# A change to a kernel

A Trainium2 kernel in Tile. Each change is traced through the code before it is run; then its result is given, and at the end why.

## The inputs

From the reference program:

~~~python
D_MODEL = 2048
BATCH = 1
SEQ = 256
DEPTH = 1
D_MIX = D_MODEL
GM_GROUPS = 8
GM_DIM = 128
GM_WIDTH = GM_GROUPS * GM_DIM
CHUNK = 128
NA_HEADS = 16
HEAD_DIM = 64
NA_WIDTH = NA_HEADS * HEAD_DIM
IN_WIDTH = 2 * GM_WIDTH + 3 * NA_WIDTH
GRID_W = 64
NA_ROWS = 8
NA_COLS = 16
N_KEYS = 128
N_EXPERTS = N_KEYS * N_KEYS
PEER_HEADS = 8
PEER_QDIM = 256
PEER_QHALF = PEER_QDIM // 2
PEER_TOPK = 16
PEER_CHUNK = 128
ALPHA = (2.0 * DEPTH) ** 0.25
BETA = (8.0 * DEPTH) ** -0.25
LN_EPS = 1e-5
kernel_name = "hymba_gmlp_natten_peer_deepnorm"
_first_inputs = setup_inputs
_narrow_inputs = setup_inputs
~~~

The reference program's inputs, by name, type and shape:

~~~text
x: float32 [1, 256, 2048]
w_in: float32 [1, 2048, 5120]
b_in: float32 [1, 5120]
v_norm_g: float32 [1, 1024]
v_norm_b: float32 [1, 1024]
w_spatial: float32 [1, 8, 128, 128]
b_spatial: float32 [1, 8, 128]
rpb: float32 [1, 16, 15, 31]
w_out: float32 [1, 2048, 2048]
b_out: float32 [1, 2048]
ln1_g: float32 [1, 2048]
ln1_b: float32 [1, 2048]
peer_wq: float32 [1, 2048, 2048]
peer_subkeys: float32 [1, 8, 2, 128, 128]
peer_u: float32 [1, 16384, 2048]
peer_v: float32 [1, 16384, 2048]
ln2_g: float32 [1, 2048]
ln2_b: float32 [1, 2048]
~~~

## The kernel

This version passes the check below. Parts that the changes do not touch are left out, as marked.

~~~python
from contextlib import ExitStack
import numpy as np
import concourse.bass as bass
import concourse.tile as tile
from concourse import mybir
from concourse._compat import with_exitstack
F32 = mybir.dt.float32
F32R = mybir.dt.float32r
I32 = mybir.dt.int32
U32 = mybir.dt.uint32
AF = mybir.ActivationFunctionType
OP = mybir.AluOpType
AX = mybir.AxisListType
P = 128
T = 256
D = 2048
KD = D // P
GRP = 8
NH = 16
HD = 64
PH = 8
TK = 16
NKEY = 128
ALPHA = 2.0 ** 0.25
EPS = 1e-5
LOW = -3.0e38
RAW_BUFS = 4
LOOK = 4
V_ORDER = list(range(64, 128)) + list(range(64))
HEAD = 3
KEPT = 8
class Unit:
    __slots__ = ("mm", "pre", "post", "early", "dest")
    def __init__(self, mm, pre=None, post=None, early=None, dest=None):
        self.mm, self.pre, self.post, self.early, self.dest = mm, pre, post, early, dest
@with_exitstack
def tile_encoder_block(ctx: ExitStack, tc: tile.TileContext, a, out):
    nc = tc.nc
    vec, act, pool, pe = nc.vector, nc.scalar, nc.gpsimd, nc.tensor
    const = ctx.enter_context(tc.tile_pool(name="const", bufs=1))
    xsp = ctx.enter_context(tc.tile_pool(name="xsp", bufs=1))
    rawp = ctx.enter_context(tc.tile_pool(name="rawp", bufs=RAW_BUFS))
    hlp = ctx.enter_context(tc.tile_pool(name="hlp", bufs=LOOK + 1))
    dram = ctx.enter_context(tc.tile_pool(name="dram", bufs=1, space=bass.MemoryType.DRAM))
    psp = ctx.enter_context(tc.tile_pool(name="psp", bufs=1, space=bass.MemoryType.PSUM))
    ctx.enter_context(tc.manual_schedule())
    def bank(i):
        return psp.tile([P, 512], F32, name=f"bank{i}", tag=f"bank{i}")
    def const_tile(shape, name, dt=F32):
        return const.tile(shape, dt, name=name, tag=name)
    def load_const(name, shape, src):
        t = const_tile(shape, name)
        pool.dma_start(t, src)
        return t
    def row_bcast(ap1d, n):
        return bass.AP(tensor=ap1d.tensor, offset=ap1d.offset, ap=[[0, P], [1, n]])
    loads, units = [], []
    def add_stream(src, us):
        assert len(us) == 2 * src.shape[0]
        for r in range(src.shape[0]):
            loads.append(src[r])
        units.extend(us)
    state = dict(split=0, mm=0, load=0)
    raws, HL = {}, {}
    lanes = {}
    posts = []
    def emit_load():
        r = state["load"]
        if r >= len(loads):
            return
        t = rawp.tile([P, 1024], F32, name="raw", tag="raw")
        nc.sync.dma_start(t, loads[r])
        raws[r] = t
        state["load"] += 1
    def emit_split():
        n = state["split"]
        if n >= len(units):
            return
        if units[n].early:
            units[n].early()
        r, h = divmod(n, 2)
        raw = raws[r][:, h * 512:(h + 1) * 512]
        if units[n].dest:
            H, L = units[n].dest()
        else:
            H = hlp.tile([P, 512], F32R, name="H", tag="H")
            L = hlp.tile([P, 512], F32R, name="L", tag="L")
        act.activation(H, raw, AF.Copy)
        vec.tensor_tensor(L, raw, H.bitcast(F32), op=OP.subtract)
        HL[n] = (H, L)
        state["split"] += 1
        if h == 1:
            del raws[r]
            emit_load()
    def step_lanes():
        for key in list(lanes):
            q = lanes[key]
            while q:
                try:
                    next(q[0])
                    break
                except StopIteration:
                    q.pop(0)
            if not q:
                del lanes[key]
    def add_bg(key, gen):
        lanes.setdefault(key, []).append(gen)
    def drain_lanes():
        while lanes:
            step_lanes()
    def flush_posts():
        now = posts[:]
        del posts[:]
        for f in now:
            f()
    def run_units(upto):
        while state["mm"] < upto:
            while state["split"] <= state["mm"] + LOOK and state["split"] < len(units):
                emit_split()
            n = state["mm"]
            u = units[n]
            if u.pre:
                u.pre()
            H, L = HL.pop(n)
            if u.mm:
                u.mm(H, L)
            flush_posts()
            if u.post:
                posts.append(u.post)
            state["mm"] += 1
            step_lanes()
    xs = {}
    def new_x():
        xs["H"] = xsp.tile([P, KD, T], F32R, name="xH", tag="xH")
        xs["L"] = xsp.tile([P, KD, T], F32R, name="xL", tag="xL")
    new_x()
    def stationary_units(bank_of, finish):
        st = {}
        us = []
        for j in range(4):
            def pre(j=j):
                if j == 0:
                    st["ps"] = bank_of()
            def mm(H, L, j=j):
                ps = st["ps"][:, :T]
                for i in range(4):
                    k = 4 * j + i
                    h, l = H[:, i * P:(i + 1) * P], L[:, i * P:(i + 1) * P]
                    pe.matmul(ps, lhsT=h, rhs=xs["H"][:, k, :], start=k == 0, stop=False)
                    pe.matmul(ps, lhsT=h, rhs=xs["L"][:, k, :], start=False, stop=False)
                    pe.matmul(ps, lhsT=l, rhs=xs["H"][:, k, :], start=False, stop=k == KD - 1)
            us.append(Unit(mm, pre=pre, post=(lambda: finish(st.pop("ps"))) if j == 3 else None))
        return us
    def moving_unit(sH, sL, dst, first, last, tbs=(0, 1)):
        def mm(H, L):
            for tb in tbs:
                h, l, ps = sH(tb), sL(tb), dst(tb)
                pe.matmul(ps, lhsT=h, rhs=H, start=first, stop=False)
                pe.matmul(ps, lhsT=l, rhs=H, start=False, stop=False)
                pe.matmul(ps, lhsT=h, rhs=L, start=False, stop=last)
        return mm
    pre_stack = ExitStack()
    prem = pre_stack.enter_context(tc.tile_pool(name="prem", bufs=1))
    mixH = prem.tile([P, KD, T], F32R, name="mixH")
    mixL = prem.tile([P, KD, T], F32R, name="mixL")
    res = prem.tile([P, 2, D], F32, name="res")
    q_stack = ExitStack()
    preq = q_stack.enter_context(tc.tile_pool(name="preq", bufs=1))
    qT = preq.tile([P, GRP, T], F32, name="qT")
    kT = preq.tile([P, GRP, T], F32, name="kT")
    val = preq.tile([P, 2, 1024], F32, name="val")
    vg = preq.tile([P, 2, 1024], F32, name="vg")
    uT = preq.tile([P, GRP, T], F32, name="uT")
    wsT = preq.tile([P, GRP, P], F32, name="wsT")
    bsb = preq.tile([P, GRP, P], F32, name="bsb")
    vng = preq.tile([P, 1024], F32, name="vng")
    vnb = preq.tile([P, 1024], F32, name="vnb")
    rr = {"n": 0}
    free_banks = [0, 1, 2, 7]
    def next_bank():
        i = free_banks[rr["n"] % 4]
        rr["n"] += 1
        return bank(i)
    def q_finish(b):
        def f(ps):
            vec.tensor_scalar(qT[:, b, :], ps[:, :T], binT[:, b:b + 1], HD ** -0.5, op0=OP.add, op1=OP.mult)
        return f
    def k_finish(b):
        def f(ps):
            vec.tensor_scalar(kT[:, b, :], ps[:, :T], binT[:, 8 + b:9 + b], None, op0=OP.add)
            if b == 0:
                add_bg("att1", pause(4))
            for h in range(2):
                add_bg("att%d" % h, attention(h, 2 * b + h))
        return f
    def u_finish(b):
        def f(ps):
            act.activation(uT[:, b, :], ps[:, :T], AF.Gelu, bias=binT[:, 16 + b:17 + b], scale=1.0)
        return f
    def moving_units(cg, dest, after):
        st = {}
        us = []
        def fin():
            for tb in range(2):
                vec.tensor_tensor(dest(tb), st[tb], st["b"], op=OP.add)
            if after:
                after()
        for k in range(KD):
            def pre(k=k):
                if k == 0:
                    st[0], st[1] = next_bank(), next_bank()
                    st["b"] = preq.tile([P, 512], F32, name="brow", tag="brow", bufs=1)
                    nc.sync.dma_start(st["b"], row_bcast(a["b_row"][cg], 512))
# ... lines 214 to 219 left out
    def ln_scale(st, n):
        mv = const.tile([P, 2], F32, name="mv", tag="mv", bufs=2)
        vec.bn_aggr(mv, st[:, :n, :])
        sd = const.tile([P, 1], F32, name="sd", tag="sd", bufs=2)
        act.activation(sd, mv[:, 1:2], AF.Sqrt, bias=epst, scale=1.0)
        rs = const.tile([P, 1], F32, name="rs", tag="rs", bufs=2)
        vec.reciprocal(rs, sd)
        return mv, rs
    att_stack = ExitStack()
    attp = att_stack.enter_context(tc.tile_pool(name="attp", bufs=2))
    biases = {}
    def load_bias(h):
        if h < NH and h not in biases:
            t = attp.tile([P, 2, T], F32, name="abias", tag="abias", bufs=3)
            nc.sync.dma_start(t, a["bias"][h])
            biases[h] = t
    def attention(lane, h):
# ... lines 237 to 245 left out
        s2 = attp.tile([P, 2, T], F32, name="s2", tag="s2")
        mx = attp.tile([P, 2], F32, name="mx", tag="mx")
        sm = attp.tile([P, 2], F32, name="sm", tag="sm")
# ... lines 249 to 251 left out
        nm = attp.tile([P, 2], F32, name="nm", tag="nm")
# ... lines 253 to 259 left out
        rc = attp.tile([P, 2], F32, name="rc", tag="rc")
# ... lines 261 to 269 left out
        pT = attp.tile([P, 2, T], F32, name="pT", tag="pT")
# ... lines 271 to 279 left out
        vec.tensor_tensor(mixL[o:o + HD, GRP + j, :], pv[o:o + HD, :T],
                          mixH[o:o + HD, GRP + j, :].bitcast(F32), op=OP.subtract)
    def pause(n):
        for _ in range(n):
            yield
    def v_norm():
        for tb in range(2):
# ... lines 287 to 289 left out
        mr = []
        for tb in range(2):
            st = const.tile([P, 2, 6], F32, name="bst", tag="bst", bufs=2)
# ... lines 293 to 296 left out
        for tb in range(2):
# ... lines 298 to 308 left out
    def spatial(g):
        ps = bank(5 + g % 2)
        for n in range(2):
            pe.matmul(ps[:, n * P:(n + 1) * P], lhsT=vg[:, n, g * P:(g + 1) * P], rhs=wsT[:, g, :],
                      start=True, stop=True)
        yield
        sv = attp.tile([P, 2, P], F32, name="sv", tag="sv")
        vec.tensor_tensor(sv, ps[:, :T].rearrange("p (n q) -> p n q", n=2),
                          bsb[:, None, g, :].to_broadcast([P, 2, P]), op=OP.add)
        mx = attp.tile([P, T], F32, name="mixraw", tag="mixraw")
        vec.tensor_tensor(mx, sv.rearrange("p n q -> p (n q)"), uT[:, g, :], op=OP.mult)
        yield
        act.activation(mixH[:, g, :], mx, AF.Copy)
        yield
        vec.tensor_tensor(mixL[:, g, :], mx, mixH[:, g, :].bitcast(F32), op=OP.subtract)
        yield
    mixps = {}
    def wout_units(dcs):
        us = []
        for k in range(KD):
            for dc in dcs:
                def pre(k=k, dc=dc):
                    if k == 0:
                        for tb in range(2):
                            mixps[tb, dc] = bank((0, 1, 2, 7, 3, 4, 5, 6)[dc * 2 + tb])
                us.append(Unit(
                    moving_unit(lambda tb, k=k: mixH[:, k, tb * P:(tb + 1) * P],
                                lambda tb, k=k: mixL[:, k, tb * P:(tb + 1) * P],
                                lambda tb, dc=dc: mixps[tb, dc], k == 0, k == KD - 1),
                    pre=pre, post=(lambda dc=dc: add_bg("mix", mix_done(dc))) if k == KD - 1 else None))
        return us
    def mix_done(dc):
        for tb in range(2):
            s = res[:, tb, dc * 512:(dc + 1) * 512]
            vec.tensor_tensor(s, mixps[tb, dc], s, op=OP.add)
            yield
            vec.bn_stats(x1st[tb][:, dc, :], s)
            yield
    x1st = {}
    scores = {}
    top = {}
    def wq_finish(b):
        def f(ps):
            qs = topp.tile([P, T], F32, name="qs", tag="qs", bufs=2)
            act.activation(qs, ps[:, :T], AF.Copy)
            def later():
                yield
                sp = bank(6)
                for tb in range(2):
                    pe.matmul(sp[:, tb * P:(tb + 1) * P], lhsT=qs[:, tb * P:(tb + 1) * P], rhs=subT[:, b, :],
                              start=True, stop=True)
                yield
                act.activation(scores["s"][:, :, b, :], sp[:, :T].rearrange("p (t n) -> p t n", t=2), AF.Copy)
                if b % 2 == 1:
                    for tb in range(2):
                        add_bg("topk", topk(tb, b // 2))
                if b == 15:
                    add_bg("topk", gates())
                yield
            add_bg("score", later())
        return f
    def topk(tb, h):
        tv = topp.tile([P, 2, TK], F32, name="tv", tag="tv", bufs=2)
        ti = topp.tile([P, 2, TK], U32, name="ti", tag="ti", bufs=2)
        tif = topp.tile([P, 2, TK], F32, name="tif", tag="tif", bufs=2)
        for p in range(2):
            s = scores["s"][:, tb, 2 * h + p, :]
            s2 = topp.tile([P, NKEY], F32, name="s2k", tag="s2k", bufs=2)
            vec.max(tv[:, p, 0:8], s)
            vec.max_index(ti[:, p, 0:8], tv[:, p, 0:8], s)
            vec.match_replace(out=s2, in_to_replace=tv[:, p, 0:8], in_values=s, imm_value=LOW)
            yield
            vec.max(tv[:, p, 8:16], s2)
            vec.max_index(ti[:, p, 8:16], tv[:, p, 8:16], s2)
            yield
        vec.tensor_copy(tif, ti)
        cand = topp.tile([P, TK, TK], F32, name="cand", tag="cand", bufs=2)
        vec.tensor_tensor(cand, tv[:, 0, :, None].to_broadcast([P, TK, TK]),
                          tv[:, 1, None, :].to_broadcast([P, TK, TK]), op=OP.add)
        yield
        cf = cand.rearrange("p a b -> p (a b)")
        cand2 = topp.tile([P, TK * TK], F32, name="cand2", tag="cand2", bufs=2)
        best = top["best"][:, tb, h, :]
        pos = topp.tile([P, TK], U32, name="pos", tag="pos", bufs=2)
        vec.max(best[:, 0:8], cf)
        vec.max_index(pos[:, 0:8], best[:, 0:8], cf)
        yield
        vec.match_replace(out=cand2, in_to_replace=best[:, 0:8], in_values=cf, imm_value=LOW)
        vec.max(best[:, 8:16], cand2)
        yield
        vec.max_index(pos[:, 8:16], best[:, 8:16], cand2)
        pp = topp.tile([P, 2, TK], U32, name="pp", tag="pp", bufs=2)
        vec.tensor_scalar(pp[:, 0, :], pos, 4, None, op0=OP.logical_shift_right)
        vec.tensor_scalar(pp[:, 1, :], pos, 15, None, op0=OP.bitwise_and)
        pf = topp.tile([P, 2, TK], F32, name="pf", tag="pf", bufs=2)
        vec.tensor_copy(pf, pp)
        yield
        for p in range(2):
            oh = topp.tile([P, TK, TK], F32, name="oh", tag="oh", bufs=2)
            vec.tensor_tensor(oh, pf[:, p, :, None].to_broadcast([P, TK, TK]),
                              iota[:, None, 0:TK].to_broadcast([P, TK, TK]), op=OP.is_equal)
            vec.tensor_tensor(oh, oh, tif[:, p, None, :].to_broadcast([P, TK, TK]), op=OP.mult)
            yield
            vec.tensor_reduce(top["i%d" % p][:, tb, h, :], oh, axis=AX.X, op=OP.add)
            yield
    def gates():
        for tb in range(2):
            b = top["best"][:, tb, :, :]
            e = topp.tile([P, PH, TK], F32, name="ge", tag="ge", bufs=2)
            vec.tensor_tensor(e, b, b[:, :, 0:1].to_broadcast([P, PH, TK]), op=OP.subtract)
            act.activation(e, e, AF.Exp)
            yield
            sm = topp.tile([P, PH], F32, name="gs", tag="gs", bufs=2)
            vec.tensor_reduce(sm, e, axis=AX.X, op=OP.add)
            vec.reciprocal(sm, sm)
            vec.tensor_tensor(b, e, sm[:, :, None].to_broadcast([P, PH, TK]), op=OP.mult)
            yield
        for n, src in (("i0", "i0"), ("i1", "i1"), ("g", "best")):
            ps = bank(7)
            for tb in range(2):
                pe.transpose(ps[:, tb * P:(tb + 1) * P], top[src][:, tb].rearrange("p h k -> p (h k)"), ident)
            yield
            act.activation(slot[n], ps[:, :T], AF.Copy)
            yield
        top["done"] = True
    S = {}
    done = dict(b=0, t=0)
    def s_ap(b):
        return S[b // 64][:, b % 64, :]
    def u_finish_block(b):
        def f(ps):
            nt = done["t"]
            if nt < T:
                act.activation(s_ap(b)[:, nt:], ps[:, nt:T], AF.Gelu)
            if nt:
                g = const.tile([P, T], F32, name="gel", tag="wk2")
                act.activation(g[:, :nt], ps[:, :nt], AF.Gelu)
                def gate():
                    vec.tensor_tensor(s_ap(b)[:, :nt], s_ap(b)[:, :nt], g[:, :nt], op=OP.mult)
                posts.append(gate)
            done["b"] += 1
        return f
    def token_group(tg):
        t0 = 4 * tg
        A = const.tile([P, 4, NKEY], F32, name="ohA", tag="wk0")
        B = const.tile([P, 4, NKEY], F32, name="ohB", tag="wk1")
        for i in range(4):
            vec.tensor_scalar(B[:, i, :], iota, slot["i1"][:, t0 + i:t0 + i + 1], slot["g"][:, t0 + i:t0 + i + 1],
                              op0=OP.is_equal, op1=OP.mult)
            if i % 2:
                yield
        vec.tensor_tensor(A, iota[:, None, :].to_broadcast([P, 4, NKEY]),
                          slot["i0"][:, t0:t0 + 4, None].to_broadcast([P, 4, NKEY]), op=OP.is_equal)
        yield
        yield
        ps = bank(2 + tg % 2)
        for i in range(4):
            pe.matmul(ps[:, i * P:(i + 1) * P], lhsT=A[:, i, :], rhs=B[:, i, :], start=True, stop=True)
        yield
        nb = done["b"]
        done["t"] = t0 + 4
        for sidx in range(2):
            lo, hi = 64 * sidx, 64 * sidx + 64
            src = ps.rearrange("p (t b) -> p b t", t=4)
            m = min(max(nb, lo), hi)
            if m > lo:
                d = S[sidx][:, 0:m - lo, t0:t0 + 4]
                vec.tensor_tensor(d, d, src[:, lo:m, :], op=OP.mult)
            if m < hi:
                act.activation(S[sidx][:, m - lo:64, t0:t0 + 4], src[:, m:hi, :], AF.Copy)
    W = {}
    def w_split(key, b, n, keep):
        def f():
            assert done["t"] == T and done["b"] > b
            w = (fin["keep"]("W%d" % n, [P, 2, T]) if keep
                 else const.tile([P, 2, T], F32R, name="w", tag="wk%d" % (n % 3)))
            wh, wl = w[:, 0, :], w[:, 1, :]
            act.activation(wh, s_ap(b), AF.Copy)
            vec.tensor_tensor(wl, s_ap(b), wh.bitcast(F32), op=OP.subtract)
            W[key] = (wh, wl)
        return f
    yps = {}
    def v_units(dcs, held=0):
        us = []
        for n, b in enumerate(V_ORDER):
            keep = n >= NKEY - held
            for dc in dcs:
                def pre(n=n, dc=dc):
                    if n == 0:
                        for tb in range(2):
                            yps[tb, dc] = bank((4, 5, 6, 7, 0, 1, 2, 3)[dc * 2 + tb])
                def mm(H, L, n=n, dc=dc, key=(dcs[0], b), keep=keep):
                    def part(tbs, last):
                        moving_unit(lambda tb: W[key][0][:, tb * P:(tb + 1) * P],
                                    lambda tb: W[key][1][:, tb * P:(tb + 1) * P],
                                    lambda tb: yps[tb, dc], n == 0, last, tbs)(H, L)
                    if keep:
                        part((0,), n == NKEY - 1)
                        fin["rest"].append(lambda: part((1,), n == NKEY - 1))
                    else:
                        part((0, 1), n == NKEY - 1)
                us.append(Unit(
                    mm, pre=pre, early=w_split((dcs[0], b), b, n + (NKEY if dcs[0] else 0), keep) if dc == dcs[0] else None,
                    dest=(lambda n=n: (fin["keep"]("H%d" % n, [P, 512]), fin["keep"]("L%d" % n, [P, 512]))) if keep else None,
                    post=(lambda dc=dc: fin["y"](dc)) if n == NKEY - 1 else None))
        return us
    def interleave(blocks):
        us = [u for js in zip(*blocks[:HEAD]) for u in js]
        return us + [u for b in blocks[HEAD:] for u in b]
    def x_units(j):
        r = []
        for i in range(2):
            s = slice(4 * j + 2 * i, 4 * j + 2 * i + 2)
            r.append(Unit(None, dest=lambda s=s: [xs[q][:, s, :].rearrange("p k t -> p (k t)") for q in "HL"]))
        return r
    us = []
    for cg in range(2):
        us += moving_units(cg, lambda tb, cg=cg: vg[:, tb, cg * 512:(cg + 1) * 512],
                           (lambda: add_bg("vnorm", v_norm())) if cg == 1 else None)
    for j in range(4):
        add_stream(a["xT"][j:j + 1], x_units(j))
        add_stream(a["wv"][2 * j:2 * j + 2], us[4 * j:4 * j + 4])
    add_stream(a["wv"][8:], us[16:])
    add_stream(a["wu"], [u for b in range(8) for u in stationary_units(next_bank, u_finish(b))])
    add_stream(a["wval"], [u for cg in range(2)
                           for u in moving_units(2 + cg, lambda tb, cg=cg: val[:, tb, cg * 512:(cg + 1) * 512], None)])
    add_stream(a["wqk"], [u for b in range(8) for fin in (q_finish(b), k_finish(b))
                          for u in stationary_units(next_bank, fin)])
    n_in = len(units)
    add_stream(a["wout01"], wout_units([0, 1]))
    for dc in (2, 3):
        add_stream(a["wout%d" % dc], wout_units([dc]))
    n_w1 = len(units)
    add_stream(a["wq"], interleave([stationary_units(lambda b=b: bank((4, 3, 5)[b % 3]), wq_finish(b)) for b in range(16)]))
    n_wq = len(units)
    add_stream(a["ut"], [u for b in range(NKEY) for u in stationary_units(lambda b=b: bank(b % 2), u_finish_block(b))])
    n_u = len(units)
    fin = {"rest": []}
    add_stream(a["pv0"], v_units([0, 1, 2]))
    n_v0 = len(units)
    add_stream(a["pv1"], v_units([3], held=KEPT))
    n_v1 = len(units)
    for _ in range(RAW_BUFS):
        emit_load()
    ident = const_tile([P, P], "ident")
    iota = const_tile([P, P], "iota")
    dif = preq.tile([P, P], I32, name="dif", tag="dif")
    pool.iota(dif, pattern=[[1, P]], base=0, channel_multiplier=-1)
    pool.iota(iota, pattern=[[1, P]], base=0, channel_multiplier=0, allow_small_or_imprecise_dtypes=True)
    vec.tensor_scalar(ident, dif, 0.0, None, op0=OP.is_equal)
    epst = const_tile([P, 1], "epst")
    vec.memset(epst, EPS)
    binT = load_const("binT", [P, 24], a["b_inT"])
    g1T = load_const("g1T", [P, KD], a["ln1_gT"])
    b1T = load_const("b1T", [P, KD], a["ln1_bT"])
    def prepare():
        yield from pause(10)
        nc.sync.dma_start(vng, row_bcast(a["vn_g"], 1024))
        yield from pause(6)
        nc.sync.dma_start(vnb, row_bcast(a["vn_b"], 1024))
        yield from pause(6)
        nc.sync.dma_start(wsT, a["w_sT"])
        yield from pause(6)
        nc.sync.dma_start(bsb.rearrange("p g q -> p (g q)"), row_bcast(a["b_s"], GRP * P))
        yield from pause(12)
        for tb in range(2):
# ... lines 575 to 578 left out
        for c in range(4):
            s = slice(c * 512, (c + 1) * 512)
            br = preq.tile([P, 512], F32, name="brow2", tag="brow2", bufs=1)
# ... lines 582 to 588 left out
    for tb in range(2):
        x1st[tb] = const.tile([P, 4, 6], F32, name="x1st%d" % tb, tag="x1st%d" % tb)
    run_units(n_in + 16)
    drain_lanes()
    att_stack.close()
    q_stack.close()
    lnp_stack = ExitStack()
    lnp = lnp_stack.enter_context(tc.tile_pool(name="lnp", bufs=1))
    run_units(n_w1 - 4)
    warm = const.tile([P, 1], F32, name="warm", tag="warm")
    act.activation(warm, epst, AF.Sqrt)
    run_units(n_w1)
    flush_posts()
    drain_lanes()
    new_x()
    x1d = dram.tile([P, 2, D], F32, name="x1d")
    mr = [ln_scale(x1st[tb], 4) for tb in range(2)]
    nm = const.tile([P, 1], F32, name="nm1", tag="nm1")
    vec.scalar_tensor_tensor(nm, mr[0][0][:, 0:1], -1.0, mr[0][1], op0=OP.mult, op1=OP.mult)
    def ln1_norm(c):
        s = slice(c * 512, (c + 1) * 512)
        act.activation(res[:, 0, s], res[:, 0, s], AF.Identity, bias=nm, scale=mr[0][1])
        vec.tensor_scalar(res[:, 1, s], res[:, 1, s], mr[1][0][:, 0:1], mr[1][1], op0=OP.subtract, op1=OP.mult)
    def ln1_split(c):
        x1 = lnp.tile([P, 4, T], F32, name="x1", tag="x1", bufs=2)
        for h in range(2):
            ps = bank((0, 1, 2, 7)[(2 * c + h) % 4])
            for i in range(2):
                k = 4 * c + 2 * h + i
                for tb in range(2):
                    pe.transpose(ps[:, i * T + tb * P:i * T + (tb + 1) * P], res[:, tb, k * P:(k + 1) * P], ident)
            for i in range(2):
                k = 4 * c + 2 * h + i
                if i:
                    vec.tensor_scalar(x1[:, 2 * h + i, :], ps[:, i * T:(i + 1) * T], g1T[:, k:k + 1], b1T[:, k:k + 1],
                                      op0=OP.mult, op1=OP.add)
                else:
                    act.activation(x1[:, 2 * h + i, :], ps[:, i * T:(i + 1) * T], AF.Identity, bias=b1T[:, k:k + 1],
                                   scale=g1T[:, k:k + 1])
        for h in range(2):
            s, d = slice(2 * h, 2 * h + 2), slice(4 * c + 2 * h, 4 * c + 2 * h + 2)
            act.activation(xs["H"][:, d, :], x1[:, s, :], AF.Copy)
            vec.tensor_tensor(xs["L"][:, d, :], x1[:, s, :], xs["H"][:, d, :].bitcast(F32), op=OP.subtract)
    ln1_norm(0)
    for c in range(4):
# ... lines 634 to 636 left out
        if c:
            run_units(n_w1 + HEAD * c)
    pool.dma_start(x1d, res)
    lnp_stack.close()
    pre_stack.close()
    s0_stack = ExitStack()
    s0p = s0_stack.enter_context(tc.tile_pool(name="s0p", bufs=1))
    S[0] = s0p.tile([P, 64, T], F32, name="S0")
    top_stack = ExitStack()
    topp = top_stack.enter_context(tc.tile_pool(name="topp", bufs=1))
    slot = {n: const.tile([P, T], F32, name="slot_" + n, tag="slot_" + n) for n in ("i0", "i1", "g")}
    scores["s"] = topp.tile([P, 2, 16, NKEY], F32, name="scores")
    subT = topp.tile([P, 16, NKEY], F32, name="subT")
    pool.dma_start(subT, a["subT"])
    for n in ("best", "i0", "i1"):
        top[n] = topp.tile([P, 2, PH, TK], F32, name="top_" + n)
    run_units(n_wq)
    while "done" not in top:
        run_units(state["mm"] + 1)
    top_stack.close()
    s1p_stack = ExitStack()
    s1p = s1p_stack.enter_context(tc.tile_pool(name="s1p", bufs=1))
    S[1] = s1p.tile([P, 64, T], F32, name="S1")
    for tg in range(T // 4):
        add_bg("tok", token_group(tg))
    run_units(n_u)
    flush_posts()
    flush_posts()
    drain_lanes()
    gb1 = xsp.tile([P, 2, D], F32, name="gb1", tag="xH")
    x1b = xsp.tile([P, 2, D], F32, name="x1b", tag="xL")
# ... lines 668 to 670 left out
    for tb in range(2):
        for c in range(4):
            s = slice(c * 512, (c + 1) * 512)
            pool.tensor_tensor(x1b[:, tb, s], x1b[:, tb, s], gb1[:, 0, s], op=OP.mult)
            pool.tensor_tensor(x1b[:, tb, s], x1b[:, tb, s], gb1[:, 1, s], op=OP.add)
    y_st = {tb: const.tile([P, 4, 6], F32, name="yst%d" % tb, tag="x1st%d" % tb) for tb in range(2)}
    ys = {}
    def y_done(dc, tb):
        y = ys["y"]
        s = slice(dc * 512, (dc + 1) * 512)
        vec.scalar_tensor_tensor(y[:, tb, s], x1b[:, tb, s], ALPHA, yps[tb, dc], op0=OP.mult, op1=OP.add)
        yield
        vec.bn_stats(y_st[tb][:, dc, :], y[:, tb, s])
        yield
    def y_both(dc):
        if not ys:
            ys["y"] = xsp.tile([P, 2, D], F32, name="y", tag="xH")
        if dc < 3:
            for tb in range(2):
                add_bg("y", y_done(dc, tb))
# ... lines 691 to 694 left out
    endp = end_stack.enter_context(tc.tile_pool(name="endp", bufs=1))
    fin["keep"] = lambda name, shape: endp.tile(shape, F32R, name=name, tag=name)
    g2r = endp.tile([P, D], F32, name="g2r")
    b2r = endp.tile([P, D], F32, name="b2r")
# ... lines 699 to 706 left out
    for tb in range(2):
# ... lines 708 to 710 left out
        for _ in y_done(3, tb):
            pass
        mv, rs = ln_scale(y_st[tb], 4)
        nm = const.tile([P, 1], F32, name="nm2", tag="nm2", bufs=2)
# ... lines 715 to 735 left out
    def stream(u):
        return f(u.reshape(-1, 2, P, 512).transpose(0, 2, 1, 3)).reshape(-1, P, 1024)
    def blocks(w, interleaved=False):
        n = w.shape[1] // P
        u = w.reshape(4, 4, P, n, P).transpose(3, 0, 2, 1, 4).reshape(n, 4, P, 512)
        if interleaved:
            head = u[:HEAD].transpose(1, 0, 2, 3).reshape(-1, P, 512)
            u = np.concatenate([head, u[HEAD:].reshape(-1, P, 512)])
        return stream(u)
    def columns(w):
        return w.reshape(KD, P, -1, 512).transpose(2, 0, 1, 3)
# ... lines 747 to 762 left out
    bias = i["rpb"][0][:, ro, np.clip(co, 0, 30)]
# ... lines 764 to 778 left out
def kernel(**inputs):
    import concourse.bacc as bacc
    from concourse.bass_utils import run_bass_kernel_spmd
    arrays = _layout({k: np.asarray(v) for k, v in inputs.items()})
    nc = bacc.Bacc("TRN2", target_bir_lowering=False, num_devices=1)
    a = {n: nc.dram_tensor("in_" + n, v.shape, mybir.dt.from_np(v.dtype), kind="ExternalInput").ap()
         for n, v in arrays.items()}
    out = nc.dram_tensor("out_y", (T, D), F32, kind="ExternalOutput").ap()
    with tile.TileContext(nc) as tc:
        tile_encoder_block(tc, a, out)
    r = run_bass_kernel_spmd(nc, [{"in_" + n: v for n, v in arrays.items()}], core_ids=[0])
    return r.results[0]["out_y"].reshape(1, T, D)
~~~

## The check

Each version is built for the chip and then run in the instruction-level simulator with its race detector on. The run must end, and the outputs must be finite and agree with the reference within bounds. A version can fail by a data race, a semaphore race, a deadlock, NaN or inf, wrong values, a read of memory that it has not written, or a refusal by the build. The simulator fills memory that was never written with NaN and refuses most reads of bytes that still belong to an earlier tile. Tile gives a tile its slot at its first write; tiles of one tag take their slots in the order in which the code first writes them, while other ready work may be reordered; a deadlock over slots is found when the kernel is built.

## Change 1, to the kernel above

~~~diff
--- before.py
+++ after.py
@@ -7,6 +7,7 @@
 F32 = mybir.dt.float32
 F32R = mybir.dt.float32r
 I32 = mybir.dt.int32
+BF16 = mybir.dt.bfloat16
 U32 = mybir.dt.uint32
 AF = mybir.ActivationFunctionType
 OP = mybir.AluOpType
@@ -29,6 +30,7 @@
 V_ORDER = list(range(64, 128)) + list(range(64))
 HEAD = 3
 KEPT = 8
+VEC_PER_UNIT = 0.66
 class Unit:
     __slots__ = ("mm", "pre", "post", "early", "dest")
     def __init__(self, mm, pre=None, post=None, early=None, dest=None):
@@ -92,12 +94,16 @@
         if h == 1:
             del raws[r]
             emit_load()
+    credit = {"v": 0.0}
     def step_lanes():
+        credit["v"] = min(credit["v"] + VEC_PER_UNIT, VEC_PER_UNIT)
         for key in list(lanes):
+            if credit["v"] <= -0.6:
+                break
             q = lanes[key]
             while q:
                 try:
-                    next(q[0])
+                    credit["v"] -= next(q[0]) or 0.0
                     break
                 except StopIteration:
                     q.pop(0)
@@ -361,76 +367,78 @@
                 act.activation(scores["s"][:, :, b, :], sp[:, :T].rearrange("p (t n) -> p t n", t=2), AF.Copy)
                 if b % 2 == 1:
                     for tb in range(2):
-                        add_bg("topk", topk(tb, b // 2))
+                        add_bg("topk%d" % tb, topk(tb, b // 2))
                 if b == 15:
-                    add_bg("topk", gates())
+                    for tb in range(2):
+                        add_bg("topk%d" % tb, gates(tb))
                 yield
             add_bg("score", later())
         return f
     def topk(tb, h):
-        tv = topp.tile([P, 2, TK], F32, name="tv", tag="tv", bufs=2)
-        ti = topp.tile([P, 2, TK], U32, name="ti", tag="ti", bufs=2)
-        tif = topp.tile([P, 2, TK], F32, name="tif", tag="tif", bufs=2)
+        def tile_(shape, name, dt=F32):
+            return topp.tile(shape, dt, name=name, tag="%s%d" % (name, tb), bufs=1)
+        tv, ti, tif = tile_([P, 2, TK], "tv"), tile_([P, 2, TK], "ti", U32), tile_([P, 2, TK], "tif")
         for p in range(2):
             s = scores["s"][:, tb, 2 * h + p, :]
-            s2 = topp.tile([P, NKEY], F32, name="s2k", tag="s2k", bufs=2)
+            s2 = tile_([P, NKEY], "s2k")
             vec.max(tv[:, p, 0:8], s)
             vec.max_index(ti[:, p, 0:8], tv[:, p, 0:8], s)
             vec.match_replace(out=s2, in_to_replace=tv[:, p, 0:8], in_values=s, imm_value=LOW)
-            yield
+            yield 0.7
             vec.max(tv[:, p, 8:16], s2)
             vec.max_index(ti[:, p, 8:16], tv[:, p, 8:16], s2)
-            yield
+            yield 0.5
         vec.tensor_copy(tif, ti)
-        cand = topp.tile([P, TK, TK], F32, name="cand", tag="cand", bufs=2)
+        cand, cand2 = tile_([P, TK, TK], "cand"), tile_([P, TK * TK], "cand2")
         vec.tensor_tensor(cand, tv[:, 0, :, None].to_broadcast([P, TK, TK]),
                           tv[:, 1, None, :].to_broadcast([P, TK, TK]), op=OP.add)
-        yield
+        yield 0.45
         cf = cand.rearrange("p a b -> p (a b)")
-        cand2 = topp.tile([P, TK * TK], F32, name="cand2", tag="cand2", bufs=2)
         best = top["best"][:, tb, h, :]
-        pos = topp.tile([P, TK], U32, name="pos", tag="pos", bufs=2)
+        pos = tile_([P, TK], "pos", U32)
         vec.max(best[:, 0:8], cf)
         vec.max_index(pos[:, 0:8], best[:, 0:8], cf)
-        yield
+        yield 0.7
         vec.match_replace(out=cand2, in_to_replace=best[:, 0:8], in_values=cf, imm_value=LOW)
         vec.max(best[:, 8:16], cand2)
-        yield
+        yield 0.7
         vec.max_index(pos[:, 8:16], best[:, 8:16], cand2)
-        pp = topp.tile([P, 2, TK], U32, name="pp", tag="pp", bufs=2)
+        pp = tile_([P, 2, TK], "pp", U32)
         vec.tensor_scalar(pp[:, 0, :], pos, 4, None, op0=OP.logical_shift_right)
         vec.tensor_scalar(pp[:, 1, :], pos, 15, None, op0=OP.bitwise_and)
-        pf = topp.tile([P, 2, TK], F32, name="pf", tag="pf", bufs=2)
+        pf = tile_([P, 2, TK], "pf")
         vec.tensor_copy(pf, pp)
-        yield
+        yield 0.65
         for p in range(2):
-            oh = topp.tile([P, TK, TK], F32, name="oh", tag="oh", bufs=2)
+            oh = cand if p == 0 else cand2.rearrange("p (a b) -> p a b", b=TK)
             vec.tensor_tensor(oh, pf[:, p, :, None].to_broadcast([P, TK, TK]),
                               iota[:, None, 0:TK].to_broadcast([P, TK, TK]), op=OP.is_equal)
             vec.tensor_tensor(oh, oh, tif[:, p, None, :].to_broadcast([P, TK, TK]), op=OP.mult)
-            yield
+            yield 0.7
             vec.tensor_reduce(top["i%d" % p][:, tb, h, :], oh, axis=AX.X, op=OP.add)
-            yield
-    def gates():
-        for tb in range(2):
-            b = top["best"][:, tb, :, :]
-            e = topp.tile([P, PH, TK], F32, name="ge", tag="ge", bufs=2)
-            vec.tensor_tensor(e, b, b[:, :, 0:1].to_broadcast([P, PH, TK]), op=OP.subtract)
-            act.activation(e, e, AF.Exp)
-            yield
-            sm = topp.tile([P, PH], F32, name="gs", tag="gs", bufs=2)
-            vec.tensor_reduce(sm, e, axis=AX.X, op=OP.add)
-            vec.reciprocal(sm, sm)
-            vec.tensor_tensor(b, e, sm[:, :, None].to_broadcast([P, PH, TK]), op=OP.mult)
-            yield
-        for n, src in (("i0", "i0"), ("i1", "i1"), ("g", "best")):
-            ps = bank(7)
-            for tb in range(2):
-                pe.transpose(ps[:, tb * P:(tb + 1) * P], top[src][:, tb].rearrange("p h k -> p (h k)"), ident)
-            yield
-            act.activation(slot[n], ps[:, :T], AF.Copy)
-            yield
-        top["done"] = True
+            yield 0.35
+    def gates(tb):
+        b = top["best"][:, tb, :, :]
+        e = topp.tile([P, PH, TK], F32, name="ge", tag="ge", bufs=2)
+        vec.tensor_tensor(e, b, b[:, :, 0:1].to_broadcast([P, PH, TK]), op=OP.subtract)
+        act.activation(e, e, AF.Exp)
+        yield 0.2
+        sm = topp.tile([P, PH], F32, name="gs", tag="gs", bufs=2)
+        vec.tensor_reduce(sm, e, axis=AX.X, op=OP.add)
+        vec.reciprocal(sm, sm)
+        vec.tensor_tensor(b, e, sm[:, :, None].to_broadcast([P, PH, TK]), op=OP.mult)
+        yield 0.5
+        s = slice(tb * P, (tb + 1) * P)
+        for n, src in (("i0", "i0"), ("i1", "i1"), ("hi", "best")):
+            ps = bank(6 + tb)
+            pe.transpose(ps[:, :P], top[src][:, tb].rearrange("p h k -> p (h k)"), ident)
+            yield 0.0
+            act.activation(slot[n][:, s], ps[:, :P], AF.Copy)
+            if n == "hi":
+                yield 0.0
+                vec.tensor_tensor(slot["lo"][:, s], ps[:, :P], slot["hi"][:, s].bitcast(F32), op=OP.subtract)
+            yield 0.2
+        top["done"] = top.get("done", 0) + 1
     S = {}
     done = dict(b=0, t=0)
     def s_ap(b):
@@ -441,48 +449,61 @@
             if nt < T:
                 act.activation(s_ap(b)[:, nt:], ps[:, nt:T], AF.Gelu)
             if nt:
-                g = const.tile([P, T], F32, name="gel", tag="wk2")
-                act.activation(g[:, :nt], ps[:, :nt], AF.Gelu)
+                act.activation(ps[:, :nt], ps[:, :nt], AF.Gelu)
                 def gate():
-                    vec.tensor_tensor(s_ap(b)[:, :nt], s_ap(b)[:, :nt], g[:, :nt], op=OP.mult)
+                    vec.tensor_tensor(s_ap(b)[:, :nt], s_ap(b)[:, :nt], ps[:, :nt], op=OP.mult)
                 posts.append(gate)
             done["b"] += 1
         return f
-    def token_group(tg):
-        t0 = 4 * tg
-        A = const.tile([P, 4, NKEY], F32, name="ohA", tag="wk0")
-        B = const.tile([P, 4, NKEY], F32, name="ohB", tag="wk1")
-        for i in range(4):
-            vec.tensor_scalar(B[:, i, :], iota, slot["i1"][:, t0 + i:t0 + i + 1], slot["g"][:, t0 + i:t0 + i + 1],
-                              op0=OP.is_equal, op1=OP.mult)
-            if i % 2:
-                yield
-        vec.tensor_tensor(A, iota[:, None, :].to_broadcast([P, 4, NKEY]),
-                          slot["i0"][:, t0:t0 + 4, None].to_broadcast([P, 4, NKEY]), op=OP.is_equal)
-        yield
-        yield
-        ps = bank(2 + tg % 2)
-        for i in range(4):
-            pe.matmul(ps[:, i * P:(i + 1) * P], lhsT=A[:, i, :], rhs=B[:, i, :], start=True, stop=True)
-        yield
+    def token_pair(lane, t0):
+        def rows(n):
+            return slot[n][:, t0:t0 + 2, None].to_broadcast([P, 2, NKEY])
+        cols = iota[:, None, :].to_broadcast([P, 2, NKEY])
+        E = const.tile([P, 2, NKEY], BF16, name="ohE", tag="ohE%d" % lane)
+        A = const.tile([P, 2, NKEY], F32R, name="ohA", tag="wa%d" % lane)
+        B = const.tile([P, 2, 2, NKEY], F32R, name="ohB", tag="wb%d" % lane)
+        vec.tensor_tensor(E, cols, rows("i1"), op=OP.is_equal)
+        vec.tensor_tensor(A, cols, rows("i0"), op=OP.is_equal)
+        yield 0.9
+        for i in range(2):
+            for j, n in enumerate(("hi", "lo")):
+                g = slot[n] if n == "lo" else slot[n].bitcast(F32)
+                act.activation(B[:, i, j, :], E[:, i, :], AF.Identity, scale=g[:, t0 + i:t0 + i + 1])
+        yield 0.0
+        ps = bank(2 + lane).rearrange("p (t j b) -> p t j b", t=2, j=2)
+        for i in range(2):
+            pe.matmul(ps[:, i].rearrange("p j b -> p (j b)"), lhsT=A[:, i, :],
+                      rhs=B[:, i].rearrange("p j b -> p (j b)"), start=True, stop=True)
+        yield 0.0
+        G = const.tile([P, 2, NKEY], F32, name="G", tag="wa%d" % lane)
+        act.activation(G, ps[:, :, 0, :], AF.Copy)
+        yield 0.0
+        vec.tensor_tensor(G, G, ps[:, :, 1, :], op=OP.add)
+        yield 0.35
+        while done["t"] != t0:
+            yield 0.0
         nb = done["b"]
-        done["t"] = t0 + 4
+        done["t"] = t0 + 2
+        src = G.rearrange("p t b -> p b t")
         for sidx in range(2):
             lo, hi = 64 * sidx, 64 * sidx + 64
-            src = ps.rearrange("p (t b) -> p b t", t=4)
             m = min(max(nb, lo), hi)
             if m > lo:
-                d = S[sidx][:, 0:m - lo, t0:t0 + 4]
+                d = S[sidx][:, 0:m - lo, t0:t0 + 2]
                 vec.tensor_tensor(d, d, src[:, lo:m, :], op=OP.mult)
             if m < hi:
-                act.activation(S[sidx][:, m - lo:64, t0:t0 + 4], src[:, m:hi, :], AF.Copy)
+                act.activation(S[sidx][:, m - lo:64, t0:t0 + 2], src[:, m:hi, :], AF.Copy)
     W = {}
     def w_split(key, b, n, keep):
         def f():
             assert done["t"] == T and done["b"] > b
-            w = (fin["keep"]("W%d" % n, [P, 2, T]) if keep
-                 else const.tile([P, 2, T], F32R, name="w", tag="wk%d" % (n % 3)))
-            wh, wl = w[:, 0, :], w[:, 1, :]
+            if keep:
+                wh, wl = [fin["keep"]("W%s%d" % (q, n), [P, T]) for q in "HL"]
+            elif n % 3 < 2:
+                w = const.tile([P, 2, T], F32R, name="w", tag="wb%d" % (n % 3))
+                wh, wl = w[:, 0, :], w[:, 1, :]
+            else:
+                wh, wl = [const.tile([P, T], F32R, name="w" + q, tag="wa%d" % i) for i, q in enumerate("HL")]
             act.activation(wh, s_ap(b), AF.Copy)
             vec.tensor_tensor(wl, s_ap(b), wh.bitcast(F32), op=OP.subtract)
             W[key] = (wh, wl)
@@ -551,7 +572,7 @@
     for _ in range(RAW_BUFS):
         emit_load()
     ident = const_tile([P, P], "ident")
-    iota = const_tile([P, P], "iota")
+    iota = const_tile([P, P], "iota", BF16)
     dif = preq.tile([P, P], I32, name="dif", tag="dif")
     pool.iota(dif, pattern=[[1, P]], base=0, channel_multiplier=-1)
     pool.iota(iota, pattern=[[1, P]], base=0, channel_multiplier=0, allow_small_or_imprecise_dtypes=True)
@@ -644,21 +665,25 @@
     S[0] = s0p.tile([P, 64, T], F32, name="S0")
     top_stack = ExitStack()
     topp = top_stack.enter_context(tc.tile_pool(name="topp", bufs=1))
-    slot = {n: const.tile([P, T], F32, name="slot_" + n, tag="slot_" + n) for n in ("i0", "i1", "g")}
+    slot = {n: const.tile([P, T], dt, name="slot_" + n, tag="slot_" + n)
+            for n, dt in (("i0", BF16), ("i1", BF16), ("hi", F32R), ("lo", F32))}
     scores["s"] = topp.tile([P, 2, 16, NKEY], F32, name="scores")
     subT = topp.tile([P, 16, NKEY], F32, name="subT")
     pool.dma_start(subT, a["subT"])
     for n in ("best", "i0", "i1"):
         top[n] = topp.tile([P, 2, PH, TK], F32, name="top_" + n)
     run_units(n_wq)
-    while "done" not in top:
+    while top.get("done", 0) < 2:
         run_units(state["mm"] + 1)
     top_stack.close()
     s1p_stack = ExitStack()
     s1p = s1p_stack.enter_context(tc.tile_pool(name="s1p", bufs=1))
     S[1] = s1p.tile([P, 64, T], F32, name="S1")
-    for tg in range(T // 4):
-        add_bg("tok", token_group(tg))
+    for t in range(0, T, 2):
+        add_bg("tok%d" % (t // 2 % 2), token_pair(t // 2 % 2, t))
+    print("topk at",state["mm"]-n_wq, "tokens", done)
+    run_units(n_u-8)
+    print("tok", done, state["mm"]-n_wq)
     run_units(n_u)
     flush_posts()
     flush_posts()
~~~

### Trace

1. The hunks in order.
 - Header: adds `BF16` and `VEC_PER_UNIT = 0.66`.
 - `step_lanes`: gains a credit and a `break` when it is at or below -0.6, so later lanes in the dict may be skipped.
 - `topk`: lanes become "topk0" and "topk1", tags become per-`tb` with bufs=1, `oh` reuses `cand`/`cand2`, and yields carry costs.
 - `gates(tb)`: uses bank 6+tb and writes slots "i0", "i1", "hi", "lo".
 - `u_finish_block`: Gelu in place in PSUM banks 0/1.
 - `token_pair`: two lanes, banks 2/3, tags ohE, wa, wb.
 - `w_split`: uses tags wb0, wb1, wa0 and wa1.
 - `iota` becomes bf16. `slot` dtypes change. "done" counts to 2. Prints are added.

2. Credit bound. Each call does `min(credit["v"] + VEC_PER_UNIT, VEC_PER_UNIT)`. If the previous call ended through the break test at or below -0.6, the next starts at or below 0.06. The cheapest `topk` yield is 0.35. With both topk lanes ahead of another lane, two yields cost at least 0.70, leaving at most -0.64, so the third lane is skipped. Question: can "score" ever stand third? Its work reads `qs`, whose tag has bufs=2.

3. Start of wq, with units u counted from n_w1. `interleave` mixes blocks 0, 1, 2 over u0..11; block b≥3 fills u=4b..4b+3. A post runs at the flush of the next unit, before `step_lanes`. So qs0, qs1, qs2 are written at u10, 11, 12. later0 takes its first yield at u10 and emits its matmuls at u11, before qs2 is written. later1's matmuls come at u14, and qs3 at u16. These trips close, because each reader is emitted before the slot's next writer.

4. later1 emits its score copy at u15 and adds topk0 and topk1. The dict order is score, topk0, topk1. Credit (start, then end):
 - u16: 0.66, score 0, topk0 0.7, topk1 0.7, end -0.74.
 - u17: -0.08, score matmul b2, 0.5 and 0.5, end -1.08.
 - u18: -0.42, copy b2, 0.7, end -1.12.
 - u19: -0.46, later3 begins, end -0.96.
 - u20: -0.30, matmul b3, 0.45, end -0.75.
 - u21: copy b3, end -0.79.
 - u22 and u23: later4 begins, matmul b4, ends -0.83 and -0.82.
 - u24: copy b4, end -0.86.
 - u25: later5 begins, topk0 0.35, topk1 0.7, end -1.25.
 - u26: -0.59, matmul b5, 0.7, end -1.29.
 - u27: -0.63, the whole call breaks.
 - u28: 0.03, copy b5, 0.35 and 0.5, end -0.82.
 Score stands first here and its readers stay in time.

5. Continuing. topk0 has now finished h=0 (twelve yields) and h=1 starts at u29.
 - u29, u30, u31: later6 first yield, matmul, copy; ends -0.86, -0.70, -0.74.
 - u32: qs7 is flushed; later6 stops and later7 begins in the same `while q`; topk0 0.5, topk1 0.45, end -1.03.
 - u33: -0.37, matmul b7, 0.45, end -0.82.
 - u34: copy b7, adds h=3, end -0.86.
 - u35: later7 stops, its queue is empty, and `del lanes[key]` removes "score". topk0 0.7, end -0.90.
 - u36: the flush for block 8 writes qs8, and `lanes.setdefault` puts "score" at the end, behind topk0 and topk1. Start -0.24, topk0 0.65, end -0.89, break.
 later8 has not run at all.

6. How long does score stay third? At u36 topk0 has 4 yields left in h=1 and 24 more in h=2 and h=3, at one per call at most. topk1 has barely passed `cand` of h=0. So for at least 28 calls both lanes are occupied, and step 2 applies to each: the end stays at or below -0.6 and score is never reached. A StopIteration in topk0 does not help, since the loop goes straight on to the next generator and charges 0.7. The first call that can reach later8 lies beyond u64, the end of wq.

7. What runs meanwhile? `wq_finish(9)` writes qs9 at u40. `wq_finish(10)` at u44 does `qs = topp.tile(... bufs=2)` and `act.activation(qs, ps[:, :T], AF.Copy)`. Its slot is that of qs8, whose only readers are the two matmuls in later8, not emitted before u64. Does look-ahead rescue this? At u44 splits exist up to u48. The H of u49 is written by an ACT instruction placed after the qs10 copy. The Trainium skill's PSUM page gives ScalarE a strict FIFO queue, and TensorE matmuls start and complete in program order. The later8 matmuls stand behind the matmuls of u49 and on, which need H. So qs10 copy waits for the later8 matmuls, they wait for u49's matmuls, those wait for the split of u49, and that waits behind the qs10 copy. The cycle is closed, under `tc.manual_schedule()` which keeps the written order.

8. Correction check on the old form: without costs, each call steps every lane, so the re-added score lane ran each unit whatever its place. The new break is what removes that.

9. Remaining places, briefly. `topk` tags with bufs=1: generators of one `tb` run one after another in a lane, and `oh` overwrites `cand` after its last reader `max_index`/`match_replace`; closed. Both `gates` are per `tb`; gates(0) uses bank 6, shared with later(), each use being a fresh tile of that tag. gates(0) is only added after b=15's score copy; closed.

10. `u_finish_block`: Gelu at flush 4b+4, gate at 4b+5, bank b%2 next written at unit 4b+8; closed. The PSUM write is fp32 by ACT, which is legal.

11. `token_pair`: G takes the tag of A after the matmul reading A was emitted; closed. The order wait `while done["t"] != t0` is met by the other lane's previous pair. One-hot bf16 values 0..127 are exact, and hi plus lo restores the gate. Matmul width 256 fits the bank.

12. `w_split`: wa and wb tiles have the same partition bytes as before (wa 1 KiB, wb 2 KiB) and their old tiles are finished after `drain_lanes`. No fault there.

13. Weighing. The starved score lane is fixed by build-time arithmetic, not timing, so it is met on every schedule, during wq, before tokens or outputs. The forecast is a deadlock over the two `qs` slots, at block 10, likely found by the build. The prints do not alter the computation.

Verdict before the run: it deadlocks (chance of passing: 6 in 100).

### Result

The version deadlocked.

~~~text
DeadlockException: Deadlock detected!
Tile x1b_17288 (needed by I-17289, InstDMACopy from kernel.py::693) is waiting for a slot of tag 'xL' of pool 'xsp' (bufs=1); all of that tag's slots are held by xL_3911.
Tile qs_4966 (needed by I-4967, InstActivation from kernel.py::359) is waiting for a slot of tag 'qs' (without tag= or offset=, a tile's tag is its name) of pool 'topp' (bufs=2); all of that tag's slots are held by qs_4796, qs_4878.
Tile raw_4974 (needed by I-4975, InstDMACopy from kernel.py::74) is waiting for a slot of tag 'raw' (without tag= or offset=, a tile's tag is its name) of pool 'rawp' (bufs=4); all of that tag's slots are held by raw_4808, raw_4845, raw_4888, raw_4931.
If the tiles on a line above must be live at the same time, raise bufs= for their tag or give some of them another tag.
  line 812, in kernel: with tile.TileContext(nc) as tc:
~~~

## Trying a fix

Steps 5 to 7 found it: qs_4966 (I-4967) is qs10, while qs_4796 and qs_4878 are qs8 and qs9. raw_4974 stalls on four held raw tiles, and x1b_17288 behind xL_3911 likewise. The repair exempts "score" from the credit break, wherever the dict puts it.

~~~diff
--- before.py
+++ after.py
@@ -99,6 +99,6 @@
         credit["v"] = min(credit["v"] + VEC_PER_UNIT, VEC_PER_UNIT)
         for key in list(lanes):
-            if credit["v"] <= -0.6:
-                break
+            if key != "score" and credit["v"] <= -0.6:
+                continue
             q = lanes[key]
             while q:
~~~

Score advances at every call and charges nothing, so each later() emits its matmuls before its qs slot is needed again. The topk and token lanes keep their budget. Top-k should finish near unit 150 of ut, below the 256 units that need S[0] alone, and tokens need about 320 more calls, below 507. The remaining risk is a hidden fault in token_pair, the bf16 comparisons or the SBUF total. Chance of passing: 84 in 100.

The patched version passed the check.

The patched version passed the simulator check and was not run on a chip. The run confirms that exempting "score" removes the deadlock, and the patch cures the fault for the check. It gives up only the pause of "score" at a spent credit, such as u27; that lane charges nothing, so the budget stays. The pass does not confirm the forecast's counts of 150 and 320. The printed code shows no other lane to mend.

## Why change 1 failed

The deciding rule comes from the code: where the written order is kept, a generator whose matmuls free a slot of a ring by reading it must emit them before the first matmul that has to wait, through the queues, for the slot's next tile, wherever its lane stands in the dict. A skip is harmless while the reads still come before that matmul, as at u27; here nothing kept the skips from running past it. Before the change `step_lanes` had no `break` on the credit and stepped each lane at every unit, which protected `qs` with bufs=2.

On a chip. The build stops while the instructions are being ordered, so no program exists and nothing reaches a chip.

The trace in hindsight. The verdict was right. Steps 5, 6 and 7 decided it and hold: "score" returns behind both topk lanes at u36, is starved past u44, and the cycle closes at `wq_finish(10)`. Step 7 took from the name `tc.manual_schedule()` that the written order is kept; no printed line shows it, and the deadlock agrees with it. The result settles that look-ahead does not rescue qs10. Step 12 gives a wrong reason: the look-ahead of `run_units(n_u)` already splits the first four units of pv0 and so calls `w_split` twice before `drain_lanes()`. What covers the wa and wb tiles is `assert done["t"] == T`, since every pair has emitted its reads of A, B and its first product into G before `done["t"]` reaches T, and the last reads of G follow in the same step. The closures for `token_pair`, `u_finish_block` and `w_split` were not settled by the failing build; the patched version, which keeps them, passed the check.

To carry over. When a budget that can skip lanes is added to a loop over background lanes, follow each lane whose reads free a ring, above all one that empties and is re-added at the end of the dict, and count how many new tiles its producer writes while the lanes in front use up the budget.
